# A change to a kernel

A Trainium2 kernel in raw Bass. Each change is traced through the code before it is run; then its result is given, and at the end why.

## The inputs

From the reference program:

~~~python
D_MODEL = 1024
BATCH = 1
SEQ = 512
DEPTH = 1
DEC_BATCH = 8
DEC_SEQ = 1
PAST_LEN = 1024
PAGE_SIZE = 128
HEAD_DIM = 64
POOL_WINDOWS = (2, 4, 8, 16)
POOL_WIDTH = D_MODEL // 4
POOL_GROUP = POOL_WIDTH // len(POOL_WINDOWS)
POOL_STATE = max(POOL_WINDOWS) - 1
NSA_WIDTH = D_MODEL // 2
NSA_HEADS = NSA_WIDTH // HEAD_DIM
NSA_KV_HEADS = 2
NSA_REP = NSA_HEADS // NSA_KV_HEADS
N_BRANCH = 3
CMP_BLOCK = 32
CMP_STRIDE = 16
CMP_HIDDEN = 2 * HEAD_DIM
SEL_BLOCK = 64
SEL_TOPK = 16
CMP_PER_SEL = SEL_BLOCK // CMP_STRIDE
WINDOW = 512
FORCE_BONUS = 1000.0
MEM_LEN = 256
MEM_WIDTH = D_MODEL - POOL_WIDTH - NSA_WIDTH
MEM_HEADS = 4
MEM_HEAD_DIM = MEM_WIDTH // MEM_HEADS
ROPE_DIM = HEAD_DIM // 4
ROPE_THETA = 500000.0
N_EXPERT_GROUPS = 4
EXPERTS_PER_GROUP = 8
TOP_K_INNER = 2
EXPERT_FF = 512
Q_BLOCK = 128
N_KV_SLOTS = 4
NSA_KV_WIDTH = N_BRANCH * 2 * NSA_KV_HEADS * HEAD_DIM
GATE_WIDTH = NSA_HEADS * N_BRANCH
EPS = 1e-6
~~~

The reference program's inputs, by name, type and shape:

~~~text
x_prompt: float32 [1, 512, 1024]
x_sample: float32 [8, 1, 1024]
cache_kv: float32 [1, 80, 128, 4, 2, 64]
cache_win: float32 [1, 8, 512, 2, 2, 64]
state_pool: float32 [1, 8, 15, 256]
cache_mem_kv: float32 [1, 8, 256, 2, 4, 64]
page_table: int32 [8, 8]
mem_prompt: float32 [1, 256, 1024]
g_attn: float32 [1, 1024]
w_in: float32 [1, 1024, 1816]
g_q: float32 [1, 64]
g_k: float32 [1, 3, 64]
pe_cmp: float32 [1, 2, 32, 64]
w_cmp1: float32 [1, 2, 2048, 128]
w_cmp2: float32 [1, 2, 128, 64]
w_pool: float32 [1, 4, 64, 64]
s_pool: float32 [1, 256]
g_mem: float32 [1, 1024]
w_mem_kv: float32 [1, 1024, 512]
g_mq: float32 [1, 64]
g_mk: float32 [1, 64]
g_mix: float32 [1, 1024]
w_out: float32 [1, 1024, 1024]
g_ffn: float32 [1, 1024]
w_router1: float32 [1, 1024, 4]
b_router1: float32 [1, 4]
w_router2: float32 [1, 1024, 4, 8]
b_router2: float32 [1, 4, 8]
w_gate: float32 [1, 4, 8, 1024, 512]
w_up: float32 [1, 4, 8, 1024, 512]
w_down: float32 [1, 4, 8, 512, 1024]
~~~

## The kernel

This version passes the check below. Parts that the changes do not touch are left out, as marked.

~~~python
from contextlib import ExitStack
import concourse.bass as bass
from concourse import mybir
F32 = mybir.dt.float32
BF16 = mybir.dt.bfloat16
I32 = mybir.dt.int32
U32 = mybir.dt.uint32
ALU = mybir.AluOpType
ACT = mybir.ActivationFunctionType
AX = mybir.AxisListType
P = 128
D = 1024
KD = D // P
T = 512
NB = 8
# ... lines 16 to 18 left out
R, G = 4, 2
# ... lines 20 to 33 left out
ORDER = [0, 1, NB] + list(range(2, NB))
HALVES = [(s, hf) for s in ORDER for hf in range(2 if s < NB else 1)]
# ... lines 36 to 38 left out
ZC = ZW // 4
# ... lines 40 to 43 left out
KF = FF // P
CAP = 64
NTOK = T + NB
# ... lines 47 to 53 left out
C_ID = 0
# ... lines 55 to 60 left out
C_ONE = C_UP + P
# ... lines 62 to 83 left out
def constants():
# ... lines 85 to 100 left out
    for w, win in enumerate(WINDOWS):
# ... lines 102 to 104 left out
        before = ((tout + P - tin < win) & (tout + P - tin > 0)) / np.float32(win)
        first = ((tin <= tout) & (tout - tin < win)) / np.minimum(tout + 1, win).astype(np.float32) - eye
        for j, m in enumerate((own, before, first)):
# ... lines 108 to 135 left out
class Chain:
    def __init__(self, eng, sem):
        self.eng, self.sem, self.n = eng, sem, 0
    def then(self, ins):
        self.n += 1
        ins.then_inc(self.sem, 1)
        self.eng.wait_ge(self.sem, self.n)
class Kernel:
    def __init__(self, nc, ins, outs):
        self.nc, self.ins, self.outs = nc, ins, outs
        self.stack = ExitStack()
        self.n_sems, self.stage_sems = 0, []
    def sb(self, name, shape, dt=F32, stack=None):
        return (stack or self.stack).enter_context(self.nc.sbuf_tensor(name, shape, dt))
    def sem(self, name, stack):
        self.n_sems += 1
        s = self.nc.alloc_semaphore(f"{name}_{self.n_sems}")
        if stack is not self.stack:
            self.stage_sems.append(s)
        return s
# ... lines 156 to 169 left out
    def project(self):
        nc, I, O = self.nc, self.ins, self.outs
        st = ExitStack()
        first, sample = 2, 3
# ... lines 174 to 178 left out
        early = self.w_b[:, 0:6 * ZW].rearrange("p (k n) -> p k n", n=ZW)
# ... lines 180 to 186 left out
        w_mem = self.raw[:, 2:4, :, :, :].rearrange("p s a b c -> p (s a b) c")
        xin2 = self.xg
        xin = [xin2[:, 0, :], xin2[:, 1, :], self.w_b[:, 6 * ZW:6 * ZW + D], self.raw[:, 0, 1, :, :].rearrange("p b c -> p (b c)"),
               xbuf[:, 0:D], xbuf[:, D:2 * D], xbuf[:, 2 * D:3 * D]]
        at = 6 * ZW + D + n_items * NG + 2 * KD
        xTs = self.w_b[:, at:at + KD * NB].rearrange("p (k n) -> p k n", k=KD)
        gstat = self.w_b[:, 6 * ZW + D:6 * ZW + D + n_items * NG].rearrange("p (t n) -> p t n", n=NG)
        g_cols = self.w_b[:, 6 * ZW + D + n_items * NG:6 * ZW + D + n_items * NG + 2 * KD].rearrange("p (j k) -> p j k", j=2)
        S = lambda n: self.sem(n, st)
# ... lines 196 to 206 left out
        self.norm_done, self.turned_x, self.z_made, self.z_kept, self.heads_done, self.stored = ms_ready, xT_in_psum, z_in_psum, z_ready, z_done, stored
        memz = self.raw[:, 0, 0, :, :]
        xs = [I["mem"][j * P:(j + 1) * P, :] for j in range(2)] + [I["x"][t * P:t * P + ROWS[t], :] for t in tile_of[first:]]
        def zt(t):
            return memz[:, t, :] if t < first else z[:, tile_of[t], :]
        def turned_rows(t):
            return xTs if t == sample else xT[:, slot[t], :, :]
        def groups(t):
            return (0, MH) if t < first else (Q0, NG)
        chunks = [1, 1] + [4] * (TILES + 1)
        self.z_chunks = sum(chunks)
        self.heads_all = N_ITEMS + 1
        done = lambda t: sum(chunks[:t])
        def in_psum(t, a):
            if t < first:
                return pz[:, t, :]
            return self.ps[32 * a:32 * a + NB, 6 + a // 2, 0:ZC] if t == sample else pz[:, a, 0:ZC]
        def sync(sp):
# ... lines 225 to 252 left out
            for i in range(2):
                self.load_half(sp, i)
            sp.dma_start(self.w1[:, :, :, :], I["w_cmp1"].rearrange("q (l p) n -> p q l n", p=P)).then_inc(self.w1_in, 16)
            sp.dma_start(self.pe_pos[:, :, :], I["pe"]).then_inc(self.w1_in, 16)
            for i in range(2, 4):
                self.load_half(sp, i)
            k3 = lambda t, r: z[0:r, t, K0:K0 + 384].rearrange("p (b c) -> p b c", b=3)
            v3 = lambda t, r: z[0:r, t, V0:V0 + 384].rearrange("p (b c) -> p b c", b=3)
            for n in range(first, n_items):
# ... lines 262 to 268 left out
                dst = kv[at:at + r, :].rearrange("p (b s c) -> p b s c", b=2, s=2)
                sp.dma_start(dst[:, :, 0, :], k3(t, r)[:, 0:2, :]).then_inc(kv_stored, 16)
                sp.wait_ge(z_ready, done(n + 1))
                sp.dma_start(dst[:, :, 1, :], v3(t, r)[:, 0:2, :]).then_inc(kv_stored, 16)
# ... lines 273 to 275 left out
                else:
                    dst = O["win_s"].rearrange("(b n) c -> b n c", b=NB)[:, T - 1, :]
                    sp.dma_start(dst[:, 0:128], k3(t, r)[:, 2, :]).then_inc(stored, 16)
                    sp.dma_start(dst[:, 128:256], v3(t, r)[:, 2, :]).then_inc(stored, 16)
# ... lines 280 to 282 left out
        def gpsimd(pool):
            pool.wait_ge(win_in[3], 16)
            src = I["cache_win"].rearrange("(b n) c -> b (n c)", b=NB)
            dst = O["win_s"].rearrange("(b n) c -> b (n c)", b=NB)
            w = (T - 1) * 256
            pool.dma_start(dst[:, 0:w].rearrange("b (a n) -> b a n", a=7), src[:, 256:256 + w].rearrange("b (a n) -> b a n", a=7)).then_inc(self.moved, 16)
            src = I["state_pool"].rearrange("(b n) c -> b (n c)", b=NB)
            dst = O["pool_s"].rearrange("(b n) c -> b (n c)", b=NB)
            pool.dma_start(dst[:, 0:(STATE - 1) * 256], src[:, 256:STATE * 256]).then_inc(self.moved, 16)
        def vector(dve):
# ... lines 293 to 301 left out
            def take_x(t):
# ... lines 303 to 308 left out
                nc.vector.tensor_tensor(turned_rows(t)[:, :, 0:r], pt[:, :, 0:r], g_cols[:, 1 if t < first else 0, :].unsqueeze(2).broadcast_to([P, KD, r]),
                                        ALU.mult).then_inc(xT_ready, 1)
            def heads(t, lo, hi, part):
# ... lines 312 to 324 left out
                last = nc.vector.tensor_tensor(buf, buf, g_head[0:r, V0 - Q0:V0 - Q0 + w] if t < first else g_head[0:r, lo * HD:hi * HD], ALU.mult)
                if t < first or lo > 0:
# ... lines 327 to 333 left out
                if t == first:
# ... lines 335 to 353 left out
        def scalar(act):
# ... lines 355 to 358 left out
            def keep(t, a):
                act.wait_ge(z_in_psum, done(t) + a + 1)
                dst = memz[:, t, :] if t < first else zt(t)[0:rows[t], a * ZC:(a + 1) * ZC]
                if t != sample:
                    nc.scalar.activation(dst, in_psum(t, a), ACT.Copy, scale=stat[0:rows[t], t, 3:4]).then_inc(z_ready, 1)
                else:
                    nc.scalar.copy(dst, in_psum(t, a)).then_inc(z_ready, 1)
# ... lines 366 to 406 left out
        def tensor(pe):
# ... lines 408 to 418 left out
            def bank_free(t, a):
                if t == first and a < 2:
                    pe.wait_ge(z_ready, a + 1)
                if t > sample:
                    pe.wait_ge(z_ready, done(first if t == sample + 1 else t - 1) + a + 1)
            def product(t, a, k):
                r = rows[t]
                rhs = w_in[k][:, a * ZC:(a + 1) * ZC] if t >= first else w_mem[:, k, :]
                ins = nc.tensor.matmul(in_psum(t, a), turned_rows(t)[:, k, 0:r], rhs, start=(k == 0), stop=(k == KD - 1))
                if k == KD - 1:
                    ins.then_inc(z_in_psum, 1)
            pe.wait_ge(ident_in, 16)
            turn(0)
            for t in range(n_items):
                if first < t < n_items - 1:
                    turn(t + 1)
                pe.wait_ge(xT_ready, t + 1)
                if t < first:
                    for k in range(KD):
                        if t == 0 and k % 4 == 0:
                            pe.wait_ge(wmem_in[k // 4], 16)
                        product(t, 0, k)
                        if k == 3:
                            turn(t + 1)
                elif t == first or t == sample:
                    for a in range(4):
                        bank_free(t, a)
                    for k in range(KD):
                        if t == first and k % 2 == 0:
                            pe.wait_ge(win_in[k // 2], 16)
                        for a in range(4):
                            product(t, a, k)
                        if t == first and k == 5:
                            turn(t + 1)
                else:
                    for a in range(chunks[t]):
                        bank_free(t, a)
                        for k in range(KD):
                            product(t, a, k)
        st.close()
        return sync, gpsimd, vector, scalar, tensor, last_roots
# ... lines 460 to 466 stand in the diff
            return
        src = self.ins["cache_kv"].rearrange("(g p t) c -> g p (t c)", p=64, t=2)
        for pg in range(4):
            at = sp.value_load(self.pages[0:1, bass.ds(s * NB + 4 * hf + pg, 1)], min_val=0, max_val=src.shape[0] - 1)
            half = slice(64 * (pg % 2), 64 * (pg % 2) + 64)
            sp.dma_start(dst[half, pg // 2, :, :].rearrange("p t c -> p (t c)"),
                         src[bass.ds(at, 1), :, :].rearrange("g p c -> (g p) c")).then_inc(self.kv_in[i % 4], 16)
    def gather_half(self, pool, i):
        s, hf = HALVES[i]
# ... lines 476 to 484 stand in the diff
        act.dma_start(self.winK[:, b % 2, :, :], srcw[b, :, :, 0:128]).then_inc(self.wk_in[b % 2], 16)
        act.dma_start(self.memK[:, b % 2, :, :], srcm[b, :, :, 0:256]).then_inc(self.mk_in[b % 2], 16)
    def half_in(self, eng, i):
# ... lines 488 to 494 stand in the diff
        S = lambda n: self.sem(n, st)
        raw, w1 = self.raw, self.w1
        kvc = self.xg.rearrange("p u (c a t d) -> p u c a t d", c=2, a=4, t=2)
        NG3 = 3 * G * NC_S
        xk, KsT, KwT, KmT, gxk, _, xv, gxv, _, Q, Qm, w2, w2pad, imp, scb, sst, kTn, gat, g64, hbias, zb, _, winK, memK = self.front_parts(
            (3072, 1024, 512, 512, NG3, 182, 3072, NG3, 290, NB * 72, 2 * NB * 36, 128, 256, 96, 64, 16, 16, 24, 3, 2, 256, 35, 1024, 1024))
        XT = [a.rearrange("p (s g r m) -> p s g r m", s=3, g=G, r=8) for a in (xk, xv)]
        gx = [gxk, gxv]
        gt = self.os_buf[:, 0:2 * NG3].rearrange("p (q n) -> p q n", q=2)
        KmT = KmT.rearrange("p (a n) -> p a n", a=2)
        winK = self.winK = winK.rearrange("p (u j c) -> p u j c", u=2, j=4)
        memK = self.memK = memK.rearrange("p (u j c) -> p u j c", u=2, j=2)
        Qm = Qm.rearrange("p (a n) -> p a n", a=2)
        w2, w2pad, kTn = (a.rearrange("p (q n) -> p q n", q=2) for a in (w2, w2pad, kTn))
        scb, gat, g64 = scb[0:64, :], gat[0:NB, :], g64[0:64, :]
        sst = sst[0:64, :].rearrange("p (a b) -> p a b", a=4)
        imp = imp[0:64, :].rearrange("p (a b) -> p a b", a=6)
        zb = zb[0:1, :].bitcast(BF16)
        Vs = self.w_b[:, 0:8192].rearrange("p (b c t d) -> p b c t d", b=NB, c=4, t=2)
        Vw = self.w_b[:, 8192:12288].rearrange("p (b c d) -> p b c d", b=NB, c=4)
        wk_in, mk_in = self.wk_in, self.mk_in = tuple([S(f"{n}_in{j}") for j in range(2)] for n in ("wk", "mk"))
        v_in, w_in_, zeroed, steps_d, vs_ready, xt_cleared, pe_ready = (S(n) for n in (
            "v_in", "cmp_w_in", "zeroed", "stream_dve", "vs_ready", "xt_cleared", "pe_ready"))
        small_in_psum, q_ready, turned, out_a, out_d, sorted_ = (S(n) for n in (
            "small_in_psum", "q_ready", "turned", "out_a", "out_d", "sorted"))
        hid_in_psum, hx_ready, he_ready, gel_ready, kc_in_psum, vc_in_psum, kc_ready, vc_ready = (S(n) for n in (
            "hid_in_psum", "hx_ready", "he_ready", "gel_ready", "kc_in_psum", "vc_in_psum", "kc_ready", "vc_ready"))
        gate_out, gate_in, gclamp, gexp, gsig = (S(n) for n in ("gate_out", "gate_in", "gclamp", "gexp", "gsig"))
        om_in_psum, om_ready = S("om_in_psum"), S("om_ready")
        scored, cs_in_psum, ec, pc, imp_in_psum, es, ps_ready, pT_in_psum, pT_ready, o_in_psum, oT_ready, os_in_psum = (S(n) for n in (
            "scored", "cs_in_psum", "ec", "pc", "imp_in_psum", "es", "ps_ready", "pT_in_psum", "pT_ready", "o_in_psum", "oT_ready", "os_in_psum"))
        win_taken, sel_taken, page_known = S("win_taken"), S("sel_taken"), S("page_known")
# ... lines 527 to 531 left out
        first = {s: sum(units[r] for r in ORDER[:j]) for j, s in enumerate(ORDER)}
        NUNIT = sum(units.values())
        half_of = {h: i for i, h in enumerate(HALVES)}
# ... lines 535 to 539 left out
        by_act = lambda n: sum(on_act[0:n])
# ... lines 541 to 546 left out
        def turned_unit(s, u):
            src = ps[:, bank_of[first[s] + u], :]
            return src.rearrange("p (g m r) -> p g r m", g=G, r=8) if u < 4 else src
        earlier = [max((m for m in range(n) if bank_of[m] == bank_of[n]), default=None) for n in range(NUNIT)]
        def after_half(i):
            s, hf = HALVES[i]
            return first[s] + (2 if s == NB else 5 + hf)
        def half_free(eng, i):
            eng.wait_ge(sorted_, i + 1)
            eng.wait_ge(vs_ready, sum(s < NB for s, _ in HALVES[:i + 1]))
            eng.wait_ge(turned, after_half(i))
# ... lines 558 to 570 left out
        def vector(dve):
            ch = Chain(dve, steps_d)
            def out(s):
                for u in range(units[s]):
                    if not on_act[first[s] + u]:
                        dve.wait_ge(turned, first[s] + u + 1)
# ... lines 577 to 617 left out
            def peak(j, rows, src, mark):
                ch.then(nc.vector.tensor_reduce(sst[0:rows, j, 0:1], src, AX.X, ALU.max))
# ... lines 620 to 659 left out
                                            ssb[:, 0:PAST].rearrange("p (c t k j) -> p c k t j", c=4, t=2, k=4), AX.XY, ALU.max))
            dve.wait_ge(gate_in, 16 * NB)
            dve.wait_ge(es, 3)
            weights(2, 64, swb[:, 1:513], g64[:, 2:3], None)
            ch.then(nc.vector.tensor_scalar(dgn[:, 1, :], self.c(C_ID, 64, 64), swb[:, 512:513], None, ALU.mult))
            marks["wp"] = ch.n
            dve.wait_ge(imp_in_psum, 1)
            ch.then(nc.vector.tensor_scalar(scb[:, 0:NC_S], scb[:, 0:NC_S], g64[:, 0:1], None, ALU.mult))
            marks["cg"] = ch.n
            ch.then(nc.vector.tensor_reduce(imp[:, 0, :], hid[0:64, 0:64].rearrange("p (n k) -> p n k", k=4), AX.X, ALU.add))
            ch.then(nc.vector.tensor_reduce(sst[:, 0, 0:1], imp[:, 0, 1:15], AX.X, ALU.min))
            ch.then(nc.vector.scalar_tensor_tensor(imp[:, 1, 1:15], imp[:, 0, 1:15], sst[:, 0, 0:1], self.c(C_BLK, 14, 64), ALU.is_equal, ALU.mult))
            ch.then(nc.vector.tensor_reduce(sst[:, 0, 1:2], imp[:, 1, 1:15], AX.X, ALU.max))
            ch.then(nc.vector.tensor_scalar(imp[:, 2, 1:15], self.c(C_BLK, 14, 64), sst[:, 0, 1:2], NEG, ALU.is_equal, ALU.mult))
            ch.then(nc.vector.tensor_tensor(tops[:, 0:16], tops[:, 0:16], imp[:, 2, :], ALU.add))
            nc.vector.tensor_copy(tops[:, 16:17], ssb[:, 1024:1025])
            for par in range(2):
                out4 = ssb[:, 0:1024].rearrange("p (c t k j) -> p c t k j", c=4, t=2, k=4)[:, :, par, :, :]
                mask = imp[:, 2, :].rearrange("p (c k) -> p c k", c=4).unsqueeze(3).broadcast_to([64, 4, 4, 32])
                ins = nc.vector.tensor_tensor(out4, out4, mask, ALU.add)
            ch.then(ins)
            peak(3, 64, tops[:, 0:17], "smax")
            dve.wait_ge(es, 4)
            weights(3, 64, ssb[:, 0:1025], g64[:, 1:2], None)
            ch.then(nc.vector.tensor_scalar(dgn[:, 0, :], self.c(C_ID, 64, 64), ssb[:, 1024:1025], None, ALU.mult))
            marks["sp"] = ch.n
            gelu(2, 1)
            keep_v(2)
            dve.wait_ge(o_in_psum, 4)
            nc.vector.tensor_copy(oa, win0[:, 0:256]).then_inc(oT_ready, 1)
            dve.wait_ge(os_in_psum, 1)
            nc.vector.tensor_copy(self.o_s[:, 0:512], ps[0:NB, 4, :])
        def sync(sp):
# ... lines 693 to 722 stand in the diff
                self.half_in(pool, i)
                take_kv(i)
            pool.wait_ge(self.page_of_in, 32)
            nc.gpsimd.tensor_scalar(self.page_at[:, :], self.page_rows[:, :], self.c(C_HALF, 1), float(CAP), ALU.subtract, ALU.mult).then_inc(page_known, 1)
            pool.wait_ge(page_known, 1)
            nc.gpsimd.tensor_scalar(self.page_rows[:, :], self.page_at[:, :], self.c(C_TOK, 1), None, ALU.add).then_inc(page_known, 1)
            pool.wait_ge(page_known, 2)
            pool.wait_ge(self.turned_x, N_ITEMS)
            pool.wait_ge(self.norm_done, N_ITEMS)
            nc.gpsimd.memset(zb, 0.0).then_inc(zeroed, 1)
            nc.gpsimd.memset(Q, 0.0).then_inc(zeroed, 1)
            nc.gpsimd.memset(Qm[:, :, :], 0.0).then_inc(zeroed, 1)
            nc.gpsimd.memset(w2pad[:, :, :], 0.0).then_inc(zeroed, 1)
            nc.gpsimd.memset(scb[:, :], 0.0).then_inc(zeroed, 1)
            nc.gpsimd.memset(imp[:, :, :], 0.0).then_inc(zeroed, 1)
            def sort(i):
                s, hf = HALVES[i]
                self.half_in(pool, i)
                r, h = HALVES[i - 2]
# ... lines 742 to 748 stand in the diff
                take_vs(i)
            for i in range(2, 4):
                sort(i)
            for i in range(2, 4):
                take_vs(i)
            pool.wait_ge(self.heads_done, self.heads_all)
            for q in range(2):
                nc.gpsimd.memset(XT[q][:, 2, :, :, 32:64], 0.0).then_inc(xt_cleared, 1)
            pool.wait_ge(xt_cleared, 2)
# ... lines 758 to 770 stand in the diff
                    pool.dma_start(g64[H * b:H * b + H, :], self.gate_dram[b].rearrange("(q c) -> c q", q=3)).then_inc(gate_in, 16)
# ... lines 772 to 779 stand in the diff
        def scalar(act):
            def out(s):
                for u in range(units[s]):
                    if s == ORDER[0] and u == hands_over:
                        last_roots(act)
                    if on_act[first[s] + u]:
                        act.wait_ge(turned, first[s] + u + 1)
                        nc.scalar.copy(target(s, u), turned_unit(s, u)).then_inc(out_a, 1)
                if s + 2 < NB:
                    act.wait_ge(turned, first[s] + 8)
                    self.load_new_keys(act, s + 2)
            def tanh(j, q):
                act.wait_ge(hx_ready, 2 * j + q + 1)
                nc.scalar.activation(gt[:, q, :], gt[:, q, :], ACT.Tanh, scale=0.7978845608028654).then_inc(he_ready, 1)
            out(0)
            act.wait_ge(gclamp, 1)
            nc.scalar.activation(gat[:, :], gat[:, :], ACT.Exp, scale=-1.0).then_inc(gexp, 1)
            for s in ORDER[1:3]:
                out(s)
            for j in range(2):
                a, b, c = ORDER[3 * j + 3:3 * j + 6]
                tanh(j, 0)
                out(a)
                tanh(j, 1)
                out(b)
                out(c)
            tanh(2, 0)
            act.wait_ge(scored, NB)
            for g in range(2):
                nc.scalar.copy(swb[32 * g:32 * g + 32, 1:512], ps[64:96, g, 1:512]).then_inc(win_taken, 1)
            act.wait_ge(steps_d, marks["mmax"])
            nc.scalar.activation(smb[:, :], smb[:, :], ACT.Exp, bias=sst[0:32, 1, 1:2], scale=SCALE,
                                 accum_out=sst[0:32, 1, 2:3]).then_inc(es, 1)
# ... lines 813 to 820 left out
                                 accum_out=sst[:, 2, 2:3]).then_inc(es, 1)
            act.wait_ge(steps_d, marks["smax"])
            nc.scalar.activation(ssb[:, 0:1025], ssb[:, 0:1025], ACT.Exp, bias=sst[:, 3, 1:2], scale=SCALE,
                                 accum_out=sst[:, 3, 2:3]).then_inc(es, 1)
            act.wait_ge(pT_in_psum, 1)
            nc.scalar.copy(late[:, 1568:1824], ps[:, 5, 0:256])
            nc.scalar.copy(pTc[0:NC_S, :], ps[0:NC_S, 5, 256:320])
            nc.scalar.copy(late[:, 1824:1888], ps[:, 5, 448:512])
            nc.scalar.copy(nw[:, 1, :], ps[0:NB, 5, 384:448]).then_inc(pT_ready, 1)
            act.wait_ge(pT_in_psum, 2)
            nc.scalar.copy(late[:, 1888:2400], ps[:, 4, :])
            nc.scalar.copy(nw[:, 0, :], hid[0:NB, 256:320]).then_inc(pT_ready, 1)
            tanh(2, 1)
            act.wait_ge(om_in_psum, 4)
            nc.scalar.copy(om, ps[:, 0, :]).then_inc(om_ready, 1)
            act.wait_ge(os_in_psum, 1)
            nc.scalar.copy(self.o_s[:, 512:768], ps[0:NB, 5, 0:256])
        def tensor(pe):
            ident = lambda n, at=0: self.consts[at:at + n, C_ID + at:C_ID + at + n]
            def turn(s, u):
                n = first[s] + u
                if n == 2:
                    pe.wait_ge(self.z_kept, self.z_chunks)
                if earlier[n] is not None:
                    m = earlier[n]
                    pe.wait_ge(out_a if on_act[m] else out_d, by_act(m + 1) if on_act[m] else by_dve(m + 1))
                dst = ps[:, bank_of[n], :]
                if u < 4:
                    i = half_of[s, u // 2]
                    pe.wait_ge(sorted_, i + 1)
                    for c in range(4):
                        src = kvc[:, i % 2, c % 2, 2 * (u % 2) + c // 2, :, :].rearrange("p t d -> p (t d)")
                        ins = nc.tensor.transpose(dst[:, 128 * c:128 * c + 128], src, ident(P))
# ... lines 854 to 860 stand in the diff
                        ins = nc.tensor.transpose(dst[:, 128 * c:128 * c + 128], winK[:, s % 2, c, :], ident(P))
                else:
                    pe.wait_ge(mk_in[s % 2], 16 * (s // 2 + 1))
                    for c in range(4):
                        ins = nc.tensor.transpose(dst[:, 128 * c:128 * c + 128], memK[:, s % 2, c % 2, 128 * (c // 2):128 * (c // 2) + 128], ident(P))
                ins.then_inc(turned, 1)
            def small():
                for r in range(R):
                    nc.tensor.transpose(cmp_[:, 8 * r:8 * r + 8], z[0:NB, smp, Q0 + 128 * r:Q0 + 128 * r + 128], ident(NB))
                for j in range(2):
                    nc.tensor.transpose(cmp_[:, 32 + 8 * j:40 + 8 * j], z[0:NB, smp, M0 + 128 * j:M0 + 128 * j + 128], ident(NB))
                for j in range(2):
                    ins = nc.tensor.transpose(cmp_[:, 48 + 8 * j:56 + 8 * j], z[0:NB, smp, K0 + 128 * (j + 1):K0 + 128 * (j + 2)], ident(NB))
                ins.then_inc(small_in_psum, 1)
            def compress(j, q, taps):
                if taps[0] == 0:
                    last = ORDER[3 * j + 2]
                    upto = first[last] + min(4, units[last])
                    pe.wait_ge(out_a, by_act(upto))
                    pe.wait_ge(out_d, by_dve(upto))
                    if j == 0:
                        pe.wait_ge(self.w1_in, 32)
                        pe.wait_ge(pe_ready, 2)
                        pe.wait_ge(q_ready, 1)
                    else:
                        pe.wait_ge(kc_ready if q == 0 else vc_ready, j)
                for l in taps:
                    ins = nc.tensor.matmul(ps[:, 6 + q, 0:NG3], w1[:, q, l, :],
                                           XT[q][:, :, :, l % 8, l // 8:l // 8 + NC_S].rearrange("p s g m -> p (s g) m"), start=(l == 0), stop=(l == 15))
                if l == 15:
                    ins.then_inc(hid_in_psum, 1)
            add = dict(start=False, stop=False, skip_group_check=True)
            def score(s, part):
                g = s // 4
                q = Q[:, 64 * s + 32 * g:64 * s + 32 * g + 32]
                if part == 1:
                    if s == 0:
                        pe.wait_ge(q_ready, 1)
                    pe.wait_ge(out_a, by_act(first[s] + 8))
                    pe.wait_ge(out_d, by_dve(first[s] + 8))
# ... lines 901 to 963 left out
            for j in range(2):
                nc.tensor.transpose(ps[:, 5, 448 + 32 * j:480 + 32 * j], smb[:, 128 * j:128 * j + 128], ident(32))
            for j in range(4):
                nc.tensor.transpose(ps[:, 5, 64 * j:64 * j + 64], swb[:, 128 * j:128 * j + 128], ident(64))
            nc.tensor.matmul(ps[0:NB, 5, 384:448], self.c(C_S8, NB, 64), dgn[:, 1, :], start=True, stop=True)
            nc.tensor.transpose(ps[0:NC_S, 5, 256:320], scb[:, 0:NC_S], ident(64)).then_inc(pT_in_psum, 1)
# ... lines 970 to 976 left out
            pe.wait_ge(v_in, 16 * 2 * NB)
            pe.wait_ge(vs_ready, 2 * NB)
# ... lines 979 to 981 left out
            for j in range(4):
                for b in range(NB):
                    nc.tensor.matmul(o(b), pTw[:, j, heads(b)], Vw[:, b, j, :], **add)
            pe.wait_ge(steps_d, marks["sp"])
            for j in range(8):
                nc.tensor.transpose(ps[:, 4, 64 * j:64 * j + 64], ssb[:, 128 * j:128 * j + 128], ident(64))
# ... lines 988 to 1008 left out
            for n, (src, bank, wide) in ((1, (om, 5, 256)), (0, (oa, 4, 128))):
# ... lines 1010 to 1013 left out
                for c in range(H if n == 0 else MH):
                    for u in range(2):
                        v = src[:, wide * u + (64 * (c % 2) if n == 0 else 64 * c):][:, 0:64]
# ... lines 1017 to 1045 left out
    def alloc_mix(self):
        w, ROW = self.w_b, D + 256 + 36
# ... lines 1048 to 1063 left out
        self.bands_in, self.mix_consts_in, self.cols_in, self.wout_in = (self.sem(n, self.stack) for n in ("bands_in", "mix_consts_in", "cols_in", "wout_in"))
        self.x4_in = [self.sem(f"x4_in{j}", self.stack) for j in range(TILES + 1)]
        self.rows4 = [self.xin4[:, 0, :], self.xin4[:, 1, :], self.xg[:, 0, :], self.xg[:, 1, :], self.bands[:, 0:D]]
    def kept(self):
        keep, NT = self.spare[:, HALF:], TILES + 1
        one, total, rank, pw, row = (keep[:, sum(KEEP[:j]):sum(KEEP[:j + 1])] for j in range(5))
        return one.rearrange("p (t k e) -> p t k e", t=NT, k=2), total, rank, pw.rearrange("p (t k) -> p t k", t=NT), row
    def load_mix(self, sp):
        I = self.ins
        sp.dma_start(self.w_pool, I["w_pool"].rearrange("(a p) d -> p a d", a=2)).then_inc(self.mix_consts_in, 16)
        sp.dma_start(self.state[0:NB * STATE, :], I["state_pool"]).then_inc(self.mix_consts_in, 16)
        with self.nc.allow_non_contiguous_dma("1280 gains"):
            for a, n, src in ((KD, 2, 2 * D), (0, KD, 0)):
                sp.dma_start(self.cols[:, a:a + n], I["mix_rows"][src:src + n * P].rearrange("(k p) -> p k", p=P)).then_inc(self.cols_in, 16)
# ... lines 1078 to 1083 left out
    def attend(self):
        nc, I, O = self.nc, self.ins, self.outs
        st = ExitStack()
        S = lambda n: self.sem(n, st)
# ... lines 1088 to 1101 left out
        ident, ones = self.c(C_ID, P), self.c(C_ONE, P)
        (mz_in, gclamp, gexp, steps, turned, out_a, out_d) = (S(n) for n in (
# ... lines 1104 to 1144 left out
        misc_before = lambda v: sum(at < v for at in misc_at.values())
        misc_in = lambda v: [m for m in misc if misc_at[m] == v]
        ended = lambda v: sum(e < v for e in end_of)
        squares = (1, 0, 2, 3, 4)
        pieces = [m for m in misc if m not in ("turn", "y", "ssq0", "ssq1", "ssq2", "ssq3")]
        def misc_read(eng, n):
            use = misc[n - 1] if n else None
            if use == "turn":
                eng.wait_ge(os_out, 1)
            elif use == "y":
                eng.wait_ge(ys_out, 1)
            elif use in pieces:
                eng.wait_ge(piece_out, pieces.index(use) + 1)
            elif use:
                eng.wait_ge(ms_ready, squares.index(int(use[3])) + 2)
        def shape(u):
            t, kind, rs = units[u]
            return {"cmp": (4, NC_P, 32), "mem": (2, MEM, MEM)}.get(kind, (len(rs), (t + 1) * P, (t + 1) * P))
        def view(a, u):
            n, w, s = shape(u)
            return a[:, :, 0:n * s].rearrange("p j (n s) -> p j n s", n=n)[:, :, :, 0:w]
        def prob(u):
            t, kind, rs = units[u]
            n, w, s = shape(u)
# ... lines 1169 to 1219 left out
        def tensor(pe):
            for n, (srcs, _) in enumerate(pre):
# ... lines 1222 to 1225 left out
                for c, src in enumerate(srcs):
                    ins = nc.tensor.transpose(ps[:, 4 + n % 2, 128 * c:128 * c + 128], src, ident)
                ins.then_inc(turned, 1)
# ... lines 1229 to 1256 left out
            def turn(v):
                t, kind, k = values[v]
                w = (t + 1) * P
                for j in (1, 0):
# ... lines 1261 to 1263 left out
                    for c in range(4):
                        if kind == "cmp":
                            ins = nc.tensor.transpose(ps[0:NC_P, 4 + j, 128 * c:128 * c + 128], probC[:, t % 2, j, 32 * c:32 * c + NC_P], ident)
                        elif kind == "mem":
                            ins = nc.tensor.transpose(ps[:, 4 + j, 128 * c:128 * c + 128], probM[:, t % 2, j, 128 * c:128 * c + 128], ident)
                        else:
                            ins = nc.tensor.transpose(ps[:, 4 + j, 128 * c:128 * c + 128], probS[:, int(kind == "win"), j, w * c + 128 * k:w * c + 128 * k + 128], ident)
# ... lines 1271 to 1395 left out
        def vector(dve):
            ch = Chain(dve, steps)
            nc.vector.tensor_scalar(gate[:, :, :], z[:, 0:TILES, G0:G0 + 24], -80.0, None, ALU.max).then_inc(gclamp, 1)
            for n in range(1, len(pre), 2):
                dve.wait_ge(turned, n + 1)
# ... lines 1401 to 1408 left out
            def peak(u):
                t, kind = units[u][0:2]
                n, w, s = shape(u)
# ... lines 1412 to 1436 left out
            def factor(u):
                t, kind, rs = units[u]
                n, w, s = shape(u)
# ... lines 1440 to 1546 left out
        def scalar(act):
            act.wait_ge(gclamp, 1)
            nc.scalar.activation(gate[:, :, :], gate[:, :, :], ACT.Exp, scale=-1.0).then_inc(gexp, 1)
            for n in range(0, len(pre), 2):
                act.wait_ge(turned, n + 1)
                nc.scalar.activation(pre[n][1], ps[:, 4, :], ACT.Copy, scale=-SCALE if n in queries else 1.0).then_inc(out_a, 1)
            def exp(u):
# ... lines 1554 to 1562 left out
                else:
                    n = shape(u)[0]
# ... lines 1565 to 1568 left out
            def weigh(u):
                n = shape(u)[0]
# ... lines 1571 to 1633 left out
    def mix(self):
        nc, I, O = self.nc, self.ins, self.outs
        st = ExitStack()
        S = lambda n: self.sem(n, st)
# ... lines 1638 to 1647 left out
        lg, ro, both, prod, hot_tok, hot_w, slot_hot = (room[:, sum(ROUTE[:j]):sum(ROUTE[:j + 1])] for j in range(7))
# ... lines 1649 to 1655 left out
        hcount = [sum(4 if t == TILES else 1 + (t == OUT_ORDER[-1]) for t in OUT_ORDER[2:i + 1]) for i in range(NT)]
# ... lines 1657 to 1701 left out
        def tensor(pe, last_ssq):
            ident = lambda n: self.consts[0:n, C_ID:C_ID + n]
# ... lines 1704 to 1724 left out
            def turn_hn(i):
# ... lines 1726 to 1732 left out
                for k in range(KD):
                    ins = nc.tensor.transpose(ps[:, 4 + k // 4, 128 * (k % 4):128 * (k % 4) + r], hn[0:r, i % 2, k:D:KD], ident(r))
# ... lines 1735 to 1805 left out
        def vector(dve, last_scale):
# ... lines 1807 to 1809 left out
            def first_top(dst, src, order, n, tmp):
                wide = lambda a: a.broadcast_to([P, NT, n])
                ranks = wide(self.c(order, n).unsqueeze(1))
                ch.then(nc.vector.tensor_reduce(tmp[:, :, 0:1], src, AX.X, ALU.max))
                ch.then(nc.vector.tensor_tensor(dst, src, wide(tmp[:, :, 0:1]), ALU.is_equal))
                ch.then(nc.vector.tensor_tensor(dst, dst, ranks, ALU.mult))
                ch.then(nc.vector.tensor_reduce(tmp[:, :, 1:2], dst, AX.X, ALU.max))
                ch.then(nc.vector.tensor_tensor(dst, ranks, wide(tmp[:, :, 1:2]), ALU.is_equal))
# ... lines 1818 to 1964 left out
    def load_unit(self, sp, u, parts=(0, 1)):
        n, m = u // 3, u % 3
        if m < 2:
            src = self.ins[("w_gate", "w_up")[m]].rearrange("(e p k) f -> e p k f", p=P, k=KD)[n]
            for j in parts:
                sp.dma_start(self.gate_or_up(u, j), src[:, 4 * j:4 * j + 4, :]).then_inc(self.unit_in[j][u % RING], 16)
        else:
            src = self.ins["w_down"].rearrange("(e h p j) d -> e p h j d", h=2, p=P, j=KF // 2)[n]
            for j in parts:
                sp.dma_start(self.down_half(u, j), src[:, j, :, :]).then_inc(self.unit_in[j][u % RING], 16)
    def gather(self, pool, p):
        pool.indirect_dma_start(out=self.xg[:, p % 2, :], out_offset=None, in_=self.hn_dram,
                                in_offset=bass.IndirectOffsetOnAxis(ap=self.pairs[:, p:p + 1].bitcast(U32), axis=0),
                                bounds_check=NTOK - 1, oob_is_err=False).then_inc(self.xg_in[p % 2], 16)
    def experts(self):
        nc, I, O = self.nc, self.ins, self.outs
        st = ExitStack()
        S = lambda n: self.sem(n, st)
# ... lines 1983 to 2003 left out
        o_prod, o_slot_hot, o_tile_hot, o_many, o_scan, o_place, o_row, o_last = (self.w_b[:, sum(o_sizes[:j]):sum(o_sizes[:j + 1])] for j in range(8))
# ... lines 2005 to 2007 left out
        def needed(eng):
            return eng.If(eng.value_load(self.n_over[0:1, 0:1], min_val=0, max_val=NOVER) > 0)
        def own(n):
            return slice(CAP * (n % 2), CAP * (n % 2) + CAP)
        def scatter(pool, n):
            pool.indirect_dma_start(out=O["y"], out_offset=bass.IndirectOffsetOnAxis(ap=self.halves[0:CAP, n:n + 1].bitcast(U32), axis=0),
                                    in_=yb[own(n), :], in_offset=None, bounds_check=NTOK - 1, oob_is_err=False,
                                    compute_op=ALU.add).then_inc(y_out, 16)
        def scatter_over(pool, j):
            pool.indirect_dma_start(out=rows, out_offset=bass.IndirectOffsetOnAxis(ap=self.halves[:, NEXP + j:NEXP + j + 1].bitcast(U32), axis=0),
                                    in_=yb[:, 0:D // 2], in_offset=None, bounds_check=2 * NTOK - 1, oob_is_err=False,
# ... lines 2019 to 2039 left out
        def gpsimd(pool):
# ... lines 2041 to 2053 left out
            with needed(pool):
# ... lines 2055 to 2059 left out
                for j in range(NOVER):
                    pool.indirect_dma_start(out=xg[0:CAP, 0, :], out_offset=None, in_=self.hn_dram,
                                            in_offset=bass.IndirectOffsetOnAxis(ap=self.over_rows[:, j:j + 1].bitcast(U32), axis=0),
                                            bounds_check=NTOK - 1, oob_is_err=False).then_inc(o_xg_in, 16)
# ... lines 2064 to 2068 left out
        def tensor(pe):
            def turn(out, rows, chunks):
                m, w = rows.shape
                ident = self.consts[0:m, C_ID:C_ID + m]
                for k in range(chunks):
                    dst, src = ps[:, out, m * k:m * k + m], rows[:, k:w:chunks]
                    if k == 0:
                        ins = nc.tensor.matmul(dst, src, ident, start=True, stop=True)
                    else:
                        ins = nc.tensor.transpose(dst, src, ident)
# ... lines 2079 to 2249 left out
                act.wait_ge(gate_done, n * 2 + 2)
                if n >= 2:
                    act.wait_ge(hh_ready, n - 1)
                nc.scalar.activation(gc[:, n % 2, :], ps[0:2 * CAP, n % 2, 0:FH], ACT.Tanh, scale=0.5).then_inc(ge_ready, 1)
            def take_y(n):
                act.wait_ge(y_in_psum, n * 2 + 2)
                if n >= 2:
                    act.wait_ge(y_out, 16 * (n - 1))
                for a in range(2 if n < NEXP - 1 else 1):
                    half = slice(CAP * a, CAP * a + CAP)
                    ins = nc.scalar.activation(yb[own(n), 512 * a:512 * a + 512], ps[half, 6 + n % 2, :], ACT.Copy, scale=self.slot_w[half, n:n + 1])
                ins.then_inc(y_copied, 1)
            tanh(0)
            for n in range(1, NEXP):
                tanh(n)
                take_y(n - 1)
            take_y(NEXP - 1)
            with needed(act):
                act.wait_ge(y_out, 16 * NEXP)
                with act.Fori(0, NOVER) as j:
                    act.wait_ge(o_gate_up, j + 1)
                    nc.scalar.activation(gc[:, 0, :], ps[:, 0, 0:FH], ACT.Tanh, scale=0.5).then_inc(o_ge, 1)
                    act.wait_ge(o_y_psum, j + 1)
                    nc.scalar.activation(yb[:, 0:D // 2], ps[:, 6, :], ACT.Copy, scale=self.slot_w[:, bass.ds(j + NEXP, 1)]).then_inc(o_y_ready, 1)
        return st, (sync, gpsimd, vector, scalar, tensor)
    def run(self):
        nc = self.nc
        sb = self.sb
        with self.stack:
            self.moved = self.sem("moved", self.stack)
            self.pages = sb("pages", [1, NB * NB], I32)
            self.pe_pos = sb("pe_pos", [P, 2, 16])
# ... lines 2282 to 2293 stand in the diff
            self.gate_dram = nc.dram_tensor("gate_dram", [NB, 24], F32).ap()
            self.hn_dram = nc.dram_tensor("hn_dram", [NTOK, D], F32).ap()
            self.consts = sb("consts", [P, CW])
            self.pairs = sb("pairs", [P, NEXP // 2], I32)
            self.over_rows = sb("over_rows", [CAP, NOVER], I32)
            self.halves = sb("halves", [P, NTILE], I32)
            self.slot_w = sb("slot_w", [P, NTILE])
            self.page_rows, self.page_at = self.halves[:, 0:NB * NB // 2], self.slot_w[:, 0:NB * NB // 2]
            self.xg = sb("xg", [P, 2, D])
            self.over_e = sb("over_e", [1, NOVER], I32)
            self.n_over = sb("n_over", [1, 1], I32)
            self.spare = sb("spare", [P, NSEQ * 192 + 768])
            self.os_buf = self.spare[:, NSEQ * 192:]
            self.o_s = self.os_buf[0:NB, :]
            self.kcv = self.spare[:, 0:NSEQ * 192]
            self.kcT = self.kcv[:, 0:NSEQ * 64].rearrange("p (s n) -> p s n", s=NSEQ)
            self.vc = self.kcv[0:64, NSEQ * 64:].rearrange("p (s n) -> p s n", s=NSEQ)
            room = sb("room", [P, FRONT + (TILES + 1) * ZW])
            self.front = room[:, 0:FRONT]
            self.z = room[:, FRONT:].rearrange("p (t c) -> p t c", c=ZW)
            halves = lambda a: [a[:, 0:HALF], a[:, HALF:UNIT]]
            late = 2 * UNIT + PARTS
            self.units = [halves(w[:, UNIT * j:UNIT * j + UNIT]) for w in (self.w_a, self.w_b) for j in range(3)]
            self.units += [halves(room[:, at:at + UNIT]) for at in (late + HALF, late + HALF + UNIT, 0, UNIT)]
            self.units.append([self.spare[:, 0:HALF], room[:, late:late + HALF]])
            self.project_and_stream(ExitStack())
            self.attend_to_experts()
def kernel(**inputs):
    import numpy as np
    import concourse.bacc as bacc
    from concourse.bass_utils import run_bass_kernel_spmd
    f = {k: np.asarray(v) for k, v in inputs.items()}
    heads = [g * R + r for r in range(R) for g in range(G)]
# ... lines 2327 to 2363 left out
    ins = {k: nc.dram_tensor(f"in_{k}", v.shape, mybir.dt.from_np(v.dtype), kind="ExternalInput").ap() for k, v in arrays.items()}
# ... lines 2365 to 2373 left out
~~~

## The check

Each version is built for the chip and then run in the instruction-level simulator with its race detector on. The run must end, and the outputs must be finite and agree with the reference within bounds. A version can fail by a data race, a semaphore race, a deadlock, NaN or inf, wrong values, a read of memory that it has not written, or a refusal by the build. The simulator fills memory that was never written with NaN and refuses most reads of bytes that still belong to an earlier tile. The race detector takes semaphore waits and drains, with what follows from them, as order. Queue order serves between TensorE's matmuls and transposes, except in the row-tile case below; on another engine it does not order a compute instruction's write after an earlier compute instruction's read, whatever the distance. It also counts as data races, when nothing orders them, two engines on one PSUM bank and 32-partition quadrant, reads included; two matmuls from different row tiles of one tiling mode into one bank and quadrant; and two Pool instructions in which different Q7 cores both read or both write the same 16 partitions, the cores being counted from each operand's start partition. A wait on an engine's compute instruction covers its earlier compute instructions. Most reads of SBUF or PSUM bytes last written under another tensor's name are refused, padding included.

## Change 1, to the kernel above

~~~diff
--- before.py
+++ after.py
@@ -460,7 +460,7 @@
     def load_half(self, sp, i):
         s, hf = HALVES[i]
         assert i < 4 or s == NB
-        dst = self.raw[:, i % 4, :, :, :]
+        dst = self.half_at(i)
         if s == NB:
             for c in range(2):
                 sp.dma_start(dst[:, c, :, 0:256], self.outs["kv_p"][256 * c:256 * c + 256, 0:256].rearrange("(p t) c -> p t c", t=2)).then_inc(self.kv_in[i % 4], 16)
@@ -476,9 +476,9 @@
         src = self.ins["cache_kv"].rearrange("(n t) c -> n (t c)", t=2)
         for c in range(2):
             at = 4 * s + 2 * hf + c
-            pool.indirect_dma_start(out=self.raw[:, i % 4, c, :, :].rearrange("p t c -> p (t c)"), out_offset=None, in_=src,
+            pool.indirect_dma_start(out=self.half_at(i)[:, c, :, :].rearrange("p t c -> p (t c)"), out_offset=None, in_=src,
                                     in_offset=bass.IndirectOffsetOnAxis(ap=self.page_rows[:, at:at + 1].bitcast(U32), axis=0),
-                                    bounds_check=src.shape[0] - 1, oob_is_err=False).then_inc(self.gathered[i % 4], 16)
+                                    bounds_check=src.shape[0] - 1, oob_is_err=False).then_inc(self.gathered[i % 6], 16)
     def load_new_keys(self, act, b):
         srcw = self.ins["cache_win"].rearrange("(b p j) c -> b p j c", b=NB, j=4)
         srcm = self.ins["cache_mem"].rearrange("(b p j) c -> b p j c", b=NB, j=2)
@@ -488,7 +488,9 @@
         if i < 4 or HALVES[i][0] == NB:
             eng.wait_ge(self.kv_in[i % 4], 64 if i < 4 else 96)
         else:
-            eng.wait_ge(self.gathered[i % 4], 32 * sum(HALVES[j][0] != NB for j in range(i % 4 + 4, i + 1, 4)))
+            eng.wait_ge(self.gathered[i % 6], 32 * sum(j >= 4 and HALVES[j][0] != NB for j in range(i % 6, i + 1, 6)))
+    def half_at(self, i):
+        return self.raw[:, i % 6, :, :, :] if i % 6 < 4 else self.raw_b[:, i % 6 - 4, :, :, :]
     def stream(self, last_roots):
         nc, I, O = self.nc, self.ins, self.outs
         st = ExitStack()
@@ -693,30 +695,31 @@
             sp.wait_ge(self.turned_x, N_ITEMS)
             sp.wait_ge(self.norm_done, N_ITEMS)
             sp.dma_start(w2[:, :, :], I["w_cmp2"].rearrange("q p n -> p q n")).then_inc(w_in_, 16)
-            i = half_of[NB, 0]
-            half_free(sp, i - 4)
+            sp.wait_ge(self.z_made, self.z_chunks)
             sp.wait_ge(self.kv_stored, 16 * 2 * TILES)
-            self.load_half(sp, i)
+            self.load_half(sp, half_of[NB, 0])
             srcw = I["cache_win"].rearrange("(b p j) c -> b p j c", b=NB, j=4)
             srcm = I["cache_mem"].rearrange("(b p j) c -> b p j c", b=NB, j=2)
-            for b in range(NB):
-                sp.wait_ge(turned, first[min(b + 4, NB - 1)])
-                sp.dma_start(Vw[:, b, :, :], srcw[b, :, :, 128:256]).then_inc(v_in, 16)
-            for u in range(2):
-                half_free(sp, len(HALVES) - 2 + u)
+            for i in (11, 16):
+                half_free(sp, i)
+                for b in range(4 if i == 11 else 0, 8 if i == 11 else 4):
+                    sp.dma_start(Vw[:, b, :, :], srcw[b, :, :, 128:256]).then_inc(v_in, 16)
+                if i == 11:
+                    half_free(sp, 12)
+                u = 1 if i == 11 else 0
                 for b in range(4):
                     sp.dma_start(Vm[u][:, b, :, :], srcm[4 * u + b, :, :, 256:512]).then_inc(v_in, 16)
             sp.wait_ge(self.stored, 16 * (2 + 2 * TILES + 5 + 1))
         def gpsimd(pool):
             def take_kv(i):
                 for c in range(2):
-                    ins = nc.gpsimd.tensor_copy(kvc[:, i % 2, c, :, :, :], raw[:, i % 4, c, :, 0:256].rearrange("p t (a d) -> p a t d", a=4))
+                    ins = nc.gpsimd.tensor_copy(kvc[:, i % 2, c, :, :, :], self.half_at(i)[:, c, :, 0:256].rearrange("p t (a d) -> p a t d", a=4))
                 ins.then_inc(sorted_, 1)
             def take_vs(i):
                 s, hf = HALVES[i]
                 if s < NB:
                     nc.gpsimd.tensor_copy(Vs[:, s, 2 * hf:2 * hf + 2, :, :].rearrange("p c t d -> p (c t) d"),
-                                          raw[:, i % 4, :, :, 384:512].rearrange("p c t d -> p (c t) d")).then_inc(vs_ready, 1)
+                                          self.half_at(i)[:, :, :, 384:512].rearrange("p c t d -> p (c t) d")).then_inc(vs_ready, 1)
             pool.wait_ge(self.turned_x, 2)
             pool.wait_ge(self.norm_done, 2)
             for i in range(2):
@@ -742,7 +745,8 @@
                 pool.wait_ge(turned, first[r] + 2 * h + 2)
                 take_kv(i)
             def ask(i):
-                half_free(pool, i - 4)
+                if i >= 6:
+                    half_free(pool, i - 6)
                 self.gather_half(pool, i)
             pool.wait_ge(self.z_made, self.z_chunks)
             for i in range(2):
@@ -758,13 +762,14 @@
             pool.wait_ge(self.w1_in, 32)
             for q in range(2):
                 nc.gpsimd.tensor_copy(XT[q][:, 2, 0, :, 32:34], self.pe_pos[:, q, :].rearrange("p (a r) -> p r a", r=8)).then_inc(pe_ready, 1)
-            ask(5)
-            ask(6)
+            for i in range(5, 8):
+                ask(i)
             pool.wait_ge(gsig, 1)
             pool.dma_start(self.gate_dram, gat[:, :]).then_inc(gate_out, 16)
             sort(4)
+            ask(8)
             sort(5)
-            ask(7)
+            ask(9)
             pool.wait_ge(gate_out, 16)
             with nc.allow_non_contiguous_dma("192 gates"):
                 for b in range(NB):
@@ -772,8 +777,8 @@
             for i in range(6, len(HALVES)):
                 sort(i)
                 take_vs(i - 1)
-                if i + 2 < len(HALVES):
-                    ask(i + 2)
+                if i + 4 < len(HALVES):
+                    ask(i + 4)
             take_vs(len(HALVES) - 1)
             pool.wait_ge(turned, NUNIT)
             nc.gpsimd.memset(zb2, 0.0).then_inc(zeroed, 1)
@@ -854,7 +859,7 @@
                 elif u < 6:
                     i = half_of[s, u - 4]
                     for c in range(4):
-                        ins = nc.tensor.transpose(dst[:, 128 * c:128 * c + 128], raw[:, i % 4, c // 2, c % 2, 256:384], ident(P))
+                        ins = nc.tensor.transpose(dst[:, 128 * c:128 * c + 128], self.half_at(i)[:, c // 2, c % 2, 256:384], ident(P))
                 elif u == 6:
                     pe.wait_ge(wk_in[s % 2], 16 * (s // 2 + 1))
                     for c in range(4):
@@ -2282,12 +2287,13 @@
             self.w_a = sb("w_a", [P, 3 * KD * FF])
             self.w_b = sb("w_b", [P, 3 * KD * FF])
             self.raw = self.w_a[:, 0:8192].rearrange("p (s a b c) -> p s a b c", s=4, a=2, b=2)
+            self.raw_b = self.w_b[:, 8192:12288].rearrange("p (s a b c) -> p s a b c", s=2, a=2, b=2)
             self.w1 = self.w_a[:, 8192:12288].rearrange("p (q l n) -> p q l n", q=2, l=16)
             self.kv_in = [self.sem(f"kv_in{j}", self.stack) for j in range(4)]
             self.unit_in = [[self.sem(f"unit_in{j}_{h}", self.stack) for j in range(RING)] for h in range(2)]
             self.xg_in = [self.sem(f"xg_in{j}", self.stack) for j in range(2)]
             self.pages_in, self.w1_in, self.page_of_in = (self.sem(n, self.stack) for n in ("pages_in", "w1_in", "page_of_in"))
-            self.gathered = [self.sem(f"gathered{j}", self.stack) for j in range(4)]
+            self.gathered = [self.sem(f"gathered{j}", self.stack) for j in range(6)]
             self.ps = self.stack.enter_context(nc.psum_tensor("ps", [P, 8, 512], F32))
             self.pz = self.ps[:, 0:4, :]
             self.pt = self.ps[:, 4:6, :].rearrange("p a (k t) -> p (a k) t", t=P)
~~~

### Trace

Step 1, the diff by hunk.
- `load_half`: the destination becomes `half_at(i)`.
- `gather_half`: the destination becomes `half_at(i)`, and the increment goes to `gathered[i % 6]`.
- `half_in`: the expected count for gathered halves is recomputed modulo 6. `half_at` is new: slots 0-3 are in `raw`, 4-5 in `raw_b`.
- `sync`: half 4's load drops `half_free(sp, 0)` for `z_made`. `Vw` and `Vm` loads are reordered behind `half_free` of 11, 12 and 16.
- `take_kv`, `take_vs` and PE unit 4/5 transposes read `half_at(i)`.
- `ask`: frees against `i - 6`, only when i >= 6. The ask positions move.
- `run`: `raw_b` is `w_b[:, 8192:12288]`, and `gathered` has six semaphores.

Step 2, the index table. `ORDER` is 0, 1, 8, 2..7, so `HALVES` has 17 entries: 0-3 are sequences 0 and 1, 4 is (8,0), 5 is (2,0), 11 is (5,0), 12 is (5,1), 16 is (7,1). Slots by i % 6 are: slot 0 for 0, 6, 12; slot 1 for 1, 7, 13; slot 2 for 2, 8, 14; slot 3 for 3, 9, 15; slot 4 for 4, 10, 16; slot 5 for 5, 11. Each slot is 2*2*512 = 2048 elements, so slot 4 is `w_b` 8192-10239 and slot 5 is 10240-12287. `Vs` is 0-8191, so it is disjoint. `Vw` sequences take 512 each: 0-3 lie in slot 4 and 4-7 in slot 5.

Step 3, do the `gathered` counts agree? i=5: range(5,6,6) gives 32. i=6: j=0 is excluded by `j >= 4`, j=6 counts, 32. i=10: j=4 is NB and excluded, 32. i=11: 64. i=12: 64. i=16: j=10 and 16, 64. Each half posts two DMAs of 16, which is 32. A second gather into one slot is issued after `half_free(i-6)`, whose `sorted_` follows the pool's own wait on the first. No two generations are in flight on one semaphore.

Step 4, are all halves asked for, and can an ask block forever? The asks are 5, 6, 7, then 8, 9, then i+4 for i=6..12, giving 10..16. All are there.
- `ask(6)` needs sorted 1, vs_ready 1, turned 5. `ask(7)` needs 2, 2, 6. The pool sorted halves 0-3 and ran `take_vs(0..3)` before, and those turns lie in sequence 0.
- `ask(8)` follows `sort(4)`: `half_free(2)` needs sorted 3, vs_ready 3, turned 8+5 = 13. Unit 13's turn does not need half 5, so standing before `sort(5)` is harmless.
- `ask(9)` needs `half_free(3)`: turned 14, the condition formerly met by `ask(7)` at the same place.
- `ask(10)` at i=6 needs `half_free(4)`: sorted 5, vs_ready 4 (NB excluded), turned first[8]+2. At the middle trip i=9, `ask(13)` needs `half_free(7)`, vs_ready 7; `take_vs(8)` has raised it to 8. At i=12, `ask(16)` needs `half_free(10)`. Each waits on i-2, already sorted.
No cycle appears.

Step 5, what lived in slot 5 of `w_b` before `ask(5)`, which has no free wait? Project holds `early` in 0..6*ZW, then `xin[2]`, `gstat`, `g_cols`, `xTs`. The pool has waited `z_made` in full (w_in and `xTs` consumed, `g_cols` read before that through `xT_ready`), `turned_x` and `norm_done` at `N_ITEMS` (the row tile), and `pool.wait_ge(self.heads_done, self.heads_all)` before the memsets ahead of `ask(5)`. That last wait closes `gstat`, read in the head normalisation.

Step 6, slot 4 for half 4 on SP. SP has `turned_x` and `norm_done` at `N_ITEMS`, and now `z_made` at `z_chunks`. ZW itself is left out; in_psum fits ZC columns in a bank, and Q, KV, gate and memory queries sum to 512+768+24+256 = 1560. Then 6*ZW is 9360, `xin[2]` ends at 10384, and `gstat` starts there, past slot 4's end of 10240. The bytes overwritten are w_in and `xin[2]` only, closed by those three waits. The source `kv_p` is closed by `kv_stored`.

Step 7, the removed `half_free(sp, 0)` also ordered something else: half 4 increments `kv_in[0]`, on which the pool waits 64 for half 0. Can half 4's 32 help meet that wait? The Trainium skill's DMA page warns that two transfers in flight on one semaphore can satisfy an earlier threshold. SP must therefore be behind the pool's `half_in(0)`, or behind half 0's loads, by another path. `kv_stored` at 16*2*TILES includes the last tile's keys. `last_roots(act)` runs inside stream's `out` for sequence 0, at `u == hands_over`. If an earlier unit is on ACT, ACT has done `act.wait_ge(turned, ...)`, and PE's `turn(0, 0)` waits `sorted_` 1, which follows the pool's `half_in(0)`. So the chain pool, PE, ACT would put `last_roots(act)` behind `half_in(0)`, but nothing printed puts `kv_stored` behind it. The values of `hands_over` and `on_act` are left out. A hand-over at u > 0 is what the form of the loop, and the `n == 2` wait on `z_kept`, suggest. This remains the open spot.

Step 8, half 4 at the pool: `kv_in[0]` must reach 96, which is 64 + 2*16. It agrees. The `load_half` assertion still holds for i=4.

Step 9, `Vw` and `Vm`. At i=11, `half_free(11)` frees slot 5 (no half 17), and `Vw` 4-7 land there. `half_free(12)` frees slot 0 for good, and `Vm[1]` is loaded. At i=16, `half_free(16)` frees slot 4, `Vw` 0-3 land there, then `Vm[0]`. Where `Vm` lies is left out; the old waits on halves 15 and 16 point to old slots 3 and 0. New slot 3 ends with half 15, covered by 16, and slot 0 ends with 12. This fits exactly.
`v_in` total: 4+4+4+4 = 16 DMAs, 256, and PE waits `16 * 2 * NB` = 256. A partial wait in the omitted lines cannot be ruled out, but the printed one covers all.

Step 10, do late buffers possibly laid over raw slots 1 and 2 lose time? Their last halves are 13 and 14 under both modulus 4 and 6, and slot 3's is 15 under both. Slot 0 only becomes free sooner.

Step 11, readers. `half_free` for half i requires `turned` to first+5+hf, which covers PE's unit 4+hf transposing columns 256:384; `sorted_` covers `take_kv`; `vs_ready` covers `take_vs`. For `ask(10)` over half 4, only `take_kv` reads it, and sorted 5 covers that. Half 4 fills only columns 0:256, the only ones read for NB.

Step 12, legality. `raw_b` is an SBUF view of `w_b`, defined after `w_b`; its dims match `raw`. Pool copies and PE transposes stay SBUF operands at 128 partitions. Two semaphores are added. No space grows.

Step 13, weighing. Slot arithmetic, counts and frees all close. The riskiest new access is half 4's early load into slot 4 with its shared `kv_in[0]`; the bytes are closed by `sp.wait_ge(self.z_made, self.z_chunks)`, and the semaphore is the open spot of step 7. If it failed, it would be a semaphore race. The forecast is a pass.

Verdict before the run: it passes the check (chance of passing: 75 in 100).

### Result

The version passed the check. It also gave the right result on a Trainium2 chip.

## Why change 1 passed

A near version failed with a data race:

~~~text
RaceCondition: Single-core race (core 0)
WRITE(w_b) without proper synchronization with prior op READ(w_b) which is DVE instruction #82, but this WRITE is only synchronized with DVE instructions through #78. The current op is SDMA packets on SWDGE queue 0 (qPoolDynamic) engines 0,1,2,3,4,5,6,7,8,9,10,11,12,13,14,15 (#3 on engine 0).
Prior Instruction I-195 : DVE TensorTensor wait:S[dve_step_56]>=30 out=[dt.float32@room_set+17404:[[22596, 128], [1, 1152]]] in=[dt.float32@room_set+17404:[[22596, 128], [1, 1152]], dt.float32@w_b_set+12010:[[12288, 128], [1, 18], [0, 64]]] op=AluOpType.mult  update:S[dve_step_56]++1
[cut]
~~~

From that version to this one:

~~~diff
--- before.py
+++ after.py
@@ -752,5 +752,4 @@
             for i in range(2):
                 take_vs(i)
-            ask(5)
             for i in range(2, 4):
                 sort(i)
@@ -764,6 +763,6 @@
             for q in range(2):
                 nc.gpsimd.tensor_copy(XT[q][:, 2, 0, :, 32:34], self.pe_pos[:, q, :].rearrange("p (a r) -> p r a", r=8)).then_inc(pe_ready, 1)
-            ask(6)
-            ask(7)
+            for i in range(5, 8):
+                ask(i)
             pool.wait_ge(gsig, 1)
             pool.dma_start(self.gate_dram, gat[:, :]).then_inc(gate_out, 16)
~~~

The riskiest place is slot 5, the new home of half 5: `raw_b` is `w_b[:, 8192:12288]`, so slot 5 is columns 10240 to 12287, which `project` still uses. `ask(5)` skips `half_free`, because of `if i >= 6`. Its protection must come from earlier pool waits.

The near version's message shows the hazard. DVE instruction #82 reads `w_b_set+12010`, 18 values each repeated 64 times, the per-head factors of `gstat`; a SWDGE write was ordered only after DVE #78. That write is `gather_half(pool, 5)`, as the differing lines move only `ask(5)`, which the near version put before `sort(2)` and so before `pool.wait_ge(self.heads_done, self.heads_all)`. The pool's earlier waits (`turned_x`, `norm_done`, `z_made`) do not cover the head normalisation.

Here `ask(5)` stands behind that wait, so the last `gstat` reads are done before the gather is issued. The rule is the check's: semaphore waits and drains, with what follows from them, give order.

Slot 4 is safer. Half 4's load on SP meets only the `early` weights, and `sp.wait_ge(self.z_made, self.z_chunks)` covers their matmuls. In the kernel before the change all halves lay in `raw`, part of `w_a`, so no gather could reach `gstat`.

The trace in hindsight. Step 5 decided it: it named `gstat` and the `heads_done` wait ahead of `ask(5)`.

Step 6 is false in "sum to 512+768+24+256 = 1560" as ZW. It omits the 256 pool columns. The printed `front_parts` sizes, with NC_S taken as 63, sum to 13516; (22596-13516)/5 gives ZW = 1816. So "6*ZW is 9360" should be 10896, "`xin[2]` ends at 10384" should be 11920, and "w_in and `xin[2]` only" should be w_in only. `gstat` starts at 11920, and 12010 is its row 5 (90 = 5*18).

Step 7 guessed `hands_over` and `on_act`; step 9 guessed where `Vm` lies. The simulator pass shows that nothing was reported at either place, and the chip result was right.

To carry over. When a streaming ring gains a slot over a buffer that an earlier phase still uses, find that phase's last reader of those bytes and check that the first, unguarded fill is issued behind a wait that covers it.
